# A change to a kernel

A Trainium2 kernel in Tile. Each change is traced through the code before it is run; then its result is given, and at the end why.

## The inputs

From the reference program:

~~~python
D_MODEL = 1024
BATCH = 1
SEQ = 1024
DEPTH = 1
GRID_W = 64
HEAD_DIM = 64
N_Q_HEADS = 8
N_KV_HEADS = 2
GQA_GROUP = N_Q_HEADS // N_KV_HEADS
ATTN_WIDTH = N_Q_HEADS * HEAD_DIM
KV_WIDTH = N_KV_HEADS * HEAD_DIM
Q_BLOCK = 128
AXIAL_DIM = HEAD_DIM // 2
ROPE_THETA = 10000.0
CHUNK = 128
N_GROUPS = 8
GMLP_WIDTH = 512
GROUP_DIM = GMLP_WIDTH // N_GROUPS
N_BRANCHES = 2
EPS = 1e-6
IN_SIZES = (ATTN_WIDTH, KV_WIDTH, KV_WIDTH, ATTN_WIDTH,
            GMLP_WIDTH, GMLP_WIDTH, GMLP_WIDTH, N_BRANCHES * D_MODEL)
IN_WIDTH = sum(IN_SIZES)
IN_SPLITS = tuple(int(s) for s in np.cumsum(IN_SIZES)[:-1])
kernel_name = "hybrid_gqa_axialrope_gmlp_gated_merge"
_drawn_inputs = setup_inputs
def setup_inputs(seed: int = 0) -> dict:
    key = jax.random.key(seed)
    ks = jax.random.split(key, 16)
    L = DEPTH
    nrm = lambda k, shape, fan: jax.random.normal(k, shape, jnp.float32) * (fan ** -0.5)
    return {
        "x": jax.random.normal(ks[0], (BATCH, SEQ, D_MODEL), jnp.float32),
        "norm_gain": 1.0 + 0.05 * jax.random.normal(ks[1], (L, D_MODEL), jnp.float32),
        "w_in": nrm(ks[2], (L, D_MODEL, IN_WIDTH), D_MODEL),
        "q_gain": 1.0 + 0.05 * jax.random.normal(ks[3], (L, HEAD_DIM), jnp.float32),
        "k_gain": 1.0 + 0.05 * jax.random.normal(ks[4], (L, HEAD_DIM), jnp.float32),
        "w_proj_attn": nrm(ks[5], (L, ATTN_WIDTH, D_MODEL), ATTN_WIDTH),
        "ln_v_gain": 1.0 + 0.05 * jax.random.normal(ks[6], (L, GMLP_WIDTH), jnp.float32),
        "ln_v_bias": 0.02 * jax.random.normal(ks[7], (L, GMLP_WIDTH), jnp.float32),
        "w_spatial": nrm(ks[8], (L, N_GROUPS, CHUNK, CHUNK), CHUNK),
        "b_spatial": 1.0 + 0.05 * jax.random.normal(ks[9], (L, N_GROUPS, CHUNK), jnp.float32),
        "w_proj_gmlp": nrm(ks[10], (L, GMLP_WIDTH, D_MODEL), GMLP_WIDTH),
        "b_merge": 0.02 * jax.random.normal(ks[11], (L, N_BRANCHES, D_MODEL), jnp.float32),
        "w_out": nrm(ks[12], (L, D_MODEL, D_MODEL), D_MODEL),
        "final_gain": 1.0 + 0.05 * jax.random.normal(ks[13], (D_MODEL,), jnp.float32),
    }
def setup_inputs(seed=0):
    import zlib
    import numpy as np
    out = dict(_drawn_inputs(seed))
    spreads = {}
    factors = {'q_gain': 8.0,
     'k_gain': 8.0,
     'w_proj_attn': 3.203,
     'ln_v_gain': 5.473,
     'ln_v_bias': 29.435,
     'b_spatial': 5.721,
     'b_merge': 8.0}
    for name, (base, spread) in spreads.items():
        noise = np.random.default_rng([zlib.crc32(name.encode()), seed]).standard_normal(out[name].shape)
        drawn = base * np.exp(spread * noise) if base else spread * noise
        out[name] = __import__('jax').numpy.asarray(drawn.astype(out[name].dtype))
    for name, factor in factors.items():
        out[name] = (out[name] * factor).astype(out[name].dtype)
    return out
~~~

## The kernel

This version passes the check below.

~~~python
import math
from contextlib import ExitStack
import concourse.bass as bass
import concourse.tile as tile
from concourse import mybir
from concourse.masks import make_identity
from concourse._compat import with_exitstack
F32 = mybir.dt.float32
F32R = mybir.dt.float32r
F16 = mybir.dt.float16
AF = mybir.ActivationFunctionType
ALU = mybir.AluOpType
AX = mybir.AxisListType
P = 128
NT = 8
D = 1024
EPS = 1e-6
PSCALE = 32768.0
GELU_C = math.sqrt(2.0 / math.pi)
W_VIN, W_Q, W_KV, W_TR, W_PROJ, W_OUT = 0, 4, 8, 10, 38, 46
C_GAIN, C_BM, C_LNG, C_LNB, C_BSP, C_QG, C_QGS, C_KG, C_KGS, C_COS, C_SIN, C_END = (
    0, 8, 24, 28, 32, 544, 608, 672, 736, 800, 1312, 1824)
@with_exitstack
def hybrid_block_kernel(
    ctx: ExitStack,
    tc: tile.TileContext,
    x: bass.AP,
    xT: bass.AP,
    wall: bass.AP,
    cst: bass.AP,
    fgr: bass.AP,
    wsp: bass.AP,
    out: bass.AP,
):
    nc = tc.nc
    act, dve, pool, pe = nc.scalar, nc.vector, nc.gpsimd, nc.tensor
    sb = ctx.enter_context(tc.tile_pool(name="sb", bufs=1))
    ps = ctx.enter_context(tc.tile_pool(name="ps", bufs=1, space=bass.MemoryType.PSUM))
    BUFS = {"xh": 8, "xl": 8, "T16": 3, "P": 2, "p16": 2, "ptr": 4, "og": 2, "rB": 1}
    def t4(tag, name, dt=F32, shape=(P, 1024)):
        return sb.tile(list(shape), dt, tag=tag, bufs=BUFS[tag], name=name)
    def t2(name, dt=F32):
        return sb.tile([P, 512], dt, tag="t2", bufs=4, name=name)
    def t8(tag, bufs, name, dt=F32R):
        return sb.tile([P, 2, 1024], dt, tag=tag, bufs=bufs, name=name)
    def small(name, n=1):
        return sb.tile([P, n], F32, tag=f"sm{n}", bufs=8 if n == 1 else 3, name=name)
    def const(shape, name, dt=F32):
        return sb.tile(shape, dt, tag=name, bufs=1, name=name)
    def ps_s(name):
        return ps.tile([P, 1024], F32, tag="S", bufs=2, name=name)
    def ps_o(name):
        return ps.tile([P, 512], F32, tag="o", bufs=2, name=name)
    def ps_z(name):
        return ps.tile([P, 512], F32, tag="z", bufs=2, name=name)
    def ps_oz(i, name):
        return (ps_z if i % 2 else ps_o)(name)
    def H(h):
        return slice(512 * h, 512 * h + 512)
    def C(c):
        return slice(128 * c, 128 * c + 128)
    def heads(ap):
        return ap.rearrange("p (h d) -> p h d", d=64)
    mhalf = const([P, 16], "mhalf")
    dve.memset(mhalf, -0.5)
    warm = const([P, 1], "warm")
    act.activation(warm, mhalf[:, 0:1], AF.Exp)
    cs = const([P, C_BSP], "cs")
    gain = cs[:, C_GAIN:C_GAIN + 8]
    ident = t2("ident")[:, 0:P]
    make_identity(nc, ident)
    identr = const([P, P], "identr", F32R)
    dve.tensor_copy(identr, ident)
    ones = t2("ones")[:, 0:P]
    dve.memset(ones, 1.0)
    def hi_part(eng, hi, raw):
        if eng is pool:
            pool.tensor_scalar(out=hi, in0=raw, scalar1=1.0, scalar2=1.0, op0=ALU.mult, op1=ALU.mult)
        elif eng is act:
            act.copy(hi, raw)
        else:
            dve.tensor_copy(hi, raw)
    def split(hi, lo, raw, eng, eng_lo=dve):
        hi_part(eng, hi, raw)
        eng_lo.tensor_tensor(out=lo, in0=raw, in1=hi.bitcast(F32), op=ALU.subtract)
    def load_w(i, half):
        raw = sb.tile([P, 512], F32, tag="wraw", bufs=3, name=f"wraw{i}{half}")
        nc.sync.dma_start(out=raw, in_=wall[i, :, H(half)])
        return raw
    def stream_w(i, half, eng=pool, eng_lo=dve):
        raw = load_w(i, half)
        hi = sb.tile([P, 512], F32R, tag="wh", bufs=3, name=f"wh{i}{half}")
        lo = sb.tile([P, 512], F32R, tag="wl", bufs=3, name=f"wl{i}{half}")
        split(hi, lo, raw, eng, eng_lo)
        return hi, lo
    def power_rstd(dst, ssq, n, inv):
        dve.tensor_scalar(out=dst, in0=ssq, scalar1=inv, scalar2=EPS, op0=ALU.mult, op1=ALU.add)
        pool.tensor_tensor(out=dst, in0=dst, in1=mhalf[:, 0:n], op=ALU.pow)
    xh, xl = [], []
    xsq = t4("rB", "xsq")
    def load_x(dt):
        raw = t4("T16", f"xraw{dt}")
        hi = t4("xh", f"xh{dt}", F32R)
        lo = t4("xl", f"xl{dt}", F32R)
        for r in ([H(0), H(1)] if dt == 0 else [slice(0, 1024)]):
            nc.sync.dma_start(out=raw[:, r], in_=xT[C(dt), r])
        if dt == 0:
            nc.scalar.dma_start(out=cs, in_=cst[:, 0:C_BSP])
        for r in ([H(0), H(1)] if dt == 0 else [slice(0, 1024)]):
            act.activation(hi[:, r], raw[:, r], AF.Copy, scale=gain[:, dt:dt + 1])
            dve.scalar_tensor_tensor(out=lo[:, r], in0=raw[:, r], scalar=gain[:, dt:dt + 1], in1=hi[:, r].bitcast(F32),
                                     op0=ALU.mult, op1=ALU.subtract)
        xh.append(hi)
        xl.append(lo)
        return raw
    def add_square(dt, raw):
        if dt == 0:
            act.activation(xsq, raw, AF.Square)
        else:
            sq = t4("og", f"xsq{dt}")
            act.activation(sq, raw, AF.Square)
            pool.tensor_tensor(out=xsq, in0=xsq, in1=sq, op=ALU.add)
    def mm3(o, ah, al, bh, bl, start, stop):
        pe.matmul(o, ah, bh, start=start, stop=False)
        pe.matmul(o, ah, bl, start=False, stop=False)
        pe.matmul(o, al, bh, start=False, stop=stop)
    kvb = [ps_oz(b, f"kv{b}") for b in range(4)]
    for i in range(4):
        for j in range(2):
            dt = 2 * i + j
            raw = load_x(dt)
            if j == 0:
                wh, wl = stream_w(W_KV + i // 2, i % 2)
            r = slice(256 * j, 256 * j + 256)
            for tt in range(NT):
                o = kvb[tt // 2][:, 256 * (tt % 2):256 * (tt % 2) + 256]
                mm3(o, xh[dt][:, C(tt)], xl[dt][:, C(tt)], wh[:, r], wl[:, r],
                    dt == 0 and tt % 2 == 0, dt == 7 and tt % 2 == 1)
            add_square(dt, raw)
    kn = t4("T16", "kn")
    vn = t4("og", "vn")
    for b in range(4):
        src = kvb[b].rearrange("p (t e) -> p t e", e=256)
        r = slice(256 * b, 256 * b + 256)
        act.copy(kn[:, r].rearrange("p (t e) -> p t e", e=128), src[:, :, 0:128])
        dve.tensor_copy(vn[:, r].rearrange("p (t e) -> p t e", e=128), src[:, :, 128:256])
    def nat_weights(first, dts):
        ws = []
        for dt in dts:
            raw = load_w(first + dt // 2, dt % 2)
            if dt % 2 == 0:
                hi = t4("P" if dt < 4 else "p16", f"nh{first}{dt}", F32R)
                lo = t4("ptr", f"nl{first}{dt}", F32R)
            split(hi[:, H(dt % 2)], lo[:, H(dt % 2)], raw, pool)
            ws.append((hi[:, H(dt % 2)], lo[:, H(dt % 2)]))
        return ws
    def nat_group(name, g, ws):
        sp = ps_s(f"{name}{g}")
        for dt in range(8):
            for k in range(2):
                c = C(2 * g + k)
                mm3(sp[:, H(k)], xh[dt][:, c], xl[dt][:, c], ws[dt][0], ws[dt][1], dt == 0, dt == 7)
        return sp
    wv = nat_weights(W_VIN, range(8))
    ssp = ps_z("ssx")
    for tt in range(NT):
        pe.matmul(ssp[:, 2 * tt:2 * tt + 2], xsq[:, C(tt)], ones[:, 0:2], start=True, stop=True)
    rstd = const([P, NT], "rstd")
    power_rstd(rstd, ssp[:, 0:16].rearrange("p (t k) -> p t k", k=2)[:, :, 0], NT, 1.0 / D)
    bmh = const([P, 16], "bmh")
    dve.tensor_scalar(out=bmh, in0=cs[:, C_BM:C_BM + 16], scalar1=0.5, scalar2=None, op0=ALU.mult)
    rstdh = const([P, NT], "rstdh")
    dve.tensor_scalar(out=rstdh, in0=rstd, scalar1=0.5, scalar2=None, op0=ALU.mult)
    rsq = const([P, NT], "rsq")
    dve.tensor_tensor(out=rsq, in0=rstd, in1=rstd, op=ALU.mult)
    wsh = t4("og", "wsh", F32R)
    wsl = t4("og", "wsl", F32R)
    wsr = []
    for h in range(2):
        raw = sb.tile([P, 512], F32, tag="wraw", bufs=3, name=f"wspr{h}")
        wsr.append(raw)
        nc.sync.dma_start(out=raw, in_=wsp[:, H(h)])
        split(wsh[:, H(h)], wsl[:, H(h)], raw, pool)
    bsp = t2("bsp")
    nc.sync.dma_start(out=bsp, in_=cst[:, C_BSP:C_BSP + 512])
    bterm = const([P, 4, 128], "bterm")
    for h in range(2):
        pt = ps_o(f"wsum{h}")
        pe.matmul(pt, ones, wsr[h], start=True, stop=True)
        for t in (2 * h, 2 * h + 1):
            for g2 in range(2):
                rows = slice(64 * g2, 64 * g2 + 64)
                dve.scalar_tensor_tensor(
                    out=bterm[rows, t, :], in0=pt[rows, C(2 * (t % 2) + g2)], scalar=cs[rows, C_LNB + t:C_LNB + t + 1],
                    in1=bsp[rows, C(t)], op0=ALU.mult, op1=ALU.add)
    rB = t4("rB", "rB")
    for hh in range(2):
        dg = t2(f"dg{hh}")
        for k in range(4):
            tt = 4 * hh + k
            dve.tensor_scalar(out=dg[:, C(k)], in0=identr.bitcast(F32), scalar1=rstdh[:, tt:tt + 1], scalar2=None, op0=ALU.mult)
        pt = ps_oz(hh, f"rb{hh}")
        pe.matmul(pt, ones, dg, start=True, stop=True)
        act.copy(rB[:, H(hh)], pt)
    def gelu_of_half(w, t):
        act.activation(t, w, AF.Square, scale=2.0)
        pool.tensor_scalar(out=t, in0=t, scalar1=0.044715, scalar2=1.0, op0=ALU.mult, op1=ALU.add)
        pool.tensor_tensor(out=t, in0=t, in1=w, op=ALU.mult)
        act.activation(t, t, AF.Tanh, scale=2.0 * GELU_C)
        dve.scalar_tensor_tensor(out=t, in0=t, scalar=1.0, in1=w, op0=ALU.add, op1=ALU.mult)
    def v_post(c, w):
        g = t2(f"vg{c}")
        gelu_of_half(w, g)
        st = small(f"st{c}", 6)
        dve.bn_stats(st, g)
        mv = small(f"mv{c}", 2)
        dve.bn_aggr(mv, st)
        rs = small(f"rs{c}")
        power_rstd(rs, mv[:, 1:2], 1, 1.0)
        dve.tensor_scalar(out=g, in0=g, scalar1=mv[:, 0:1], scalar2=rs, op0=ALU.subtract, op1=ALU.mult)
        vh = sb.tile([P, 512], F32R, tag="wh", bufs=3, name=f"vh{c}")
        vl = sb.tile([P, 512], F32R, tag="wl", bufs=3, name=f"vl{c}")
        split(vh, vl, g, act)
        return vh, vl
    def spatial(c, vhl):
        vh, vl = vhl
        for hp in range(2):
            pt = ps_oz(hp, f"sp{c}{hp}")
            for k in range(2):
                t = 2 * hp + k
                r = slice(256 * t, 256 * t + 256)
                mm3(pt[:, 256 * k:256 * k + 256], vh[:, C(t)], vl[:, C(t)], wsh[:, r], wsl[:, r], True, True)
            p3 = pt.rearrange("p (k i) -> p k i", k=2)
            for g2 in range(2):
                rows = slice(64 * g2, 64 * g2 + 64)
                act.copy(vm[rows, 2 * hp:2 * hp + 2, C(c)], p3[rows, :, C(g2)])
    def head_norm(src, tmp, t0, n, name):
        act.activation(tmp, src, AF.Square)
        f = small(name, 16)
        f3 = f.rearrange("p (t h) -> p t h", t=n)
        bc = [P, n, 16 // n]
        dve.tensor_reduce(out=f, in_=heads(tmp), axis=AX.X, op=ALU.add)
        dve.tensor_tensor(out=f3, in0=f3, in1=rsq[:, t0:t0 + n, None].broadcast_to(bc), op=ALU.mult)
        power_rstd(f, f, 16, 1.0 / 64)
        dve.tensor_tensor(out=f3, in0=f3, in1=rstd[:, t0:t0 + n, None].broadcast_to(bc), op=ALU.mult)
        dve.tensor_tensor(out=heads(src), in0=heads(src), in1=f[:, :, None].broadcast_to([P, 16, 64]), op=ALU.mult)
    def rope(src, tmp, A, B, n, nh):
        for k in range(n if nh > 2 else nh):
            def pick(ap, shared):
                v = ap.rearrange("p (t h a b c) -> p t h a b c", t=n, h=nh, a=2, b=2)
                return v[:, k] if nh > 2 else v[:, :, k]
            s5, t5 = pick(src, False), pick(tmp, False)
            b5 = B.rearrange("p t (a b c) -> p t a b c", a=2, b=2)
            b5 = b5[:, k:k + 1] if nh > 2 else b5
            for b in range(2):
                pool.tensor_tensor(out=t5[:, :, :, b, :], in0=s5[:, :, :, 1 - b, :],
                                   in1=b5[:, :, :, b, :].broadcast_to([P, 8, 2, 16]), op=ALU.mult)
        s4 = src.rearrange("p (t h d) -> p t h d", t=n, h=nh)
        dve.tensor_tensor(out=s4, in0=s4, in1=A[:, :, None, :].broadcast_to([P, n, nh, 64]), op=ALU.mult)
        dve.tensor_tensor(out=src, in0=src, in1=tmp, op=ALU.add)
    def q_post(g, qst):
        tmp = t4("og", f"qtmp{g}")
        head_norm(qst, tmp, 2 * g, 2, f"qf{g}")
        rope(qst, tmp, Aq[:, 2 * g:2 * g + 2], Bq[:, 2 * g:2 * g + 2], 2, 8)
        q4 = qst.rearrange("p (t h d) -> p t h d", h=8, d=64)
        for k in range(2):
            tt = 2 * g + k
            qs = t4("ptr", f"qs{tt}", F32R).rearrange("p (h d) -> p h d", d=128)
            act.copy(qs[:, :, 0:64], q4[:, k])
            dve.tensor_tensor(out=qs[:, :, 64:128], in0=q4[:, k], in1=qs[:, :, 0:64].bitcast(F32), op=ALU.subtract)
            for hh in range(2):
                pt = ps_o(f"qtp{tt}{hh}").bitcast(F32R)
                for h in range(4):
                    pe.transpose(pt[:, C(h)], qs[:, 4 * hh + h, :], identr)
                for i in range(2):
                    act.copy(qT[2 * hh + i][:, :, C(tt)],
                             pt[:, 256 * i:256 * i + 256].bitcast(F32).rearrange("p (h t) -> p h t", t=128))
    vm = sb.tile([P, 4, 1024], F32, tag="vm", bufs=1, name="vm")
    vst = {}
    def v_group(g):
        sp = nat_group("v", g, wv)
        for k in range(2):
            c = 2 * g + k
            if c % 4 == 0:
                vst["t"] = t8("qT", 4, f"vst{c}", F32)
            vst[c] = vst["t"][:, c % 4 // 2, H(c % 2)]
            act.activation(vst[c], sp[:, H(k)], AF.Copy, scale=rstdh[:, c:c + 1])
    def v_finish(g):
        for c in (2 * g, 2 * g + 1):
            spatial(c, v_post(c, vst[c]))
    v_group(0)
    v_group(1)
    v_finish(0)
    ktmp = t4("T16", "ktmp")
    rtk = t8("qT", 4, "rtk", F32)
    tq = t4("T16", "tabq")
    tabq = [tq[:, H(i)] for i in range(2)]
    nc.sync.dma_start(out=rtk[:, 0, :], in_=cst[:, C_COS:C_END])
    gq = t2("gq")
    nc.sync.dma_start(out=gq[:, 0:256], in_=cst[:, C_QG:C_QG + 256])
    dve.tensor_scalar(out=gq[:, 0:128], in0=gq[:, 0:128], scalar1=0.125, scalar2=None, op0=ALU.mult)
    for tab, o in (((rtk[:, 1, H(0)], rtk[:, 1, H(1)]), 128), (tabq, 0)):
        for half in range(2):
            pool.tensor_tensor(
                out=heads(tab[half]), in0=heads(rtk[:, 0, H(half)]),
                in1=gq[:, None, o + 64 * half:o + 64 * half + 64].broadcast_to([P, 8, 64]),
                op=ALU.mult)
    Aq, Bq = (heads(t) for t in tabq)
    Ak, Bk = (heads(rtk[:, 1, H(i)]) for i in range(2))
    vS = sb.tile([P, 8, 2, 128], F32R, tag="vS", bufs=1, name="vS")
    kT = sb.tile([P, 4, 1024], F32R, tag="kT", bufs=1, name="kT")
    v3 = vn.rearrange("p (t e) -> p t e", e=128)
    pool.tensor_tensor(out=v3, in0=v3, in1=rstd[:, :, None].broadcast_to([P, 8, 128]), op=ALU.mult)
    v4 = vn.rearrange("p (t h d) -> p t h d", h=2, d=64)
    act.copy(vS[:, :, :, 0:64], v4)
    dve.tensor_tensor(out=vS[:, :, :, 64:128], in0=v4, in1=vS[:, :, :, 0:64].bitcast(F32), op=ALU.subtract)
    head_norm(kn, ktmp, 0, 8, "kf")
    rope(kn, ktmp, Ak, Bk, 8, 2)
    kr4 = kn.rearrange("p (t v d) -> p t v d", v=2, d=64)
    for tt in range(NT):
        kd = t2(f"kd{tt}", F32R).rearrange("p (v s e d) -> p v s e d", v=2, s=2, e=2)
        pt = ps_oz(tt, f"ktp{tt}").bitcast(F32R)
        for v in range(2):
            src = kr4[:, tt, v, None, :].broadcast_to([P, 2, 64])
            act.copy(kd[:, v, 0], src)
            dve.tensor_tensor(out=kd[:, v, 1], in0=src, in1=kd[:, v, 0].bitcast(F32), op=ALU.subtract)
            for s in range(2):
                pe.transpose(pt[:, C(2 * v + s)], kd[:, v, s].rearrange("p e d -> p (e d)"), identr)
        act.copy(kT[:, :, C(tt)], pt.bitcast(F32).rearrange("p (s k) -> p s k", k=128))
    v_group(2)
    v_finish(1)
    v_group(3)
    v_finish(2)
    wq = nat_weights(W_Q, range(8))
    qsts = {}
    qT = None
    for g in range(4):
        sp = nat_group("q", g, wq)
        if g == 0:
            v_finish(3)
            for t in range(4):
                m3 = vm[:, t, :].rearrange("p (c i) -> p c i", i=128)
                dve.scalar_tensor_tensor(out=m3, in0=m3, scalar=cs[:, C_LNG + t:C_LNG + t + 1],
                                         in1=bterm[:, t:t + 1, :].broadcast_to([P, 8, 128]),
                                         op0=ALU.mult, op1=ALU.add)
        qsts[g] = t4("T16", f"qst{g}")
        act.copy(qsts[g], sp)
        if g == 1:
            qT = [t8("qT", 4, f"qT{j}") for j in range(4)]
        if g:
            q_post(g - 1, qsts[g - 1])
    q_post(3, qsts[3])
    def z_mm(o, ws, h):
        for dt in range(8):
            wh, wl = ws[dt // 4]
            pe.matmul(o, wh[:, C(dt % 4)], xh[dt][:, H(h)], start=(dt == 0), stop=False)
            pe.matmul(o, wh[:, C(dt % 4)], xl[dt][:, H(h)], start=False, stop=False)
            pe.matmul(o, wl[:, C(dt % 4)], xh[dt][:, H(h)], start=False, stop=(dt == 7))
    def silu2(zp, h, name):
        w = t2(f"{name}w")
        dve.tensor_tensor(out=w, in0=zp, in1=rB[:, H(h)], op=ALU.mult)
        t = t2(f"{name}t")
        act.activation(t, w, AF.Tanh)
        dve.scalar_tensor_tensor(out=t, in0=t, scalar=1.0, in1=w, op0=ALU.add, op1=ALU.mult)
        return t
    def fill_u(et, h, ws):
        zp = ps_z(f"u{et}{h}")
        z_mm(zp, ws, h)
        w = t2(f"uw{et}{h}")
        dve.tensor_tensor(out=w, in0=zp, in1=rB[:, H(h)], op=ALU.mult)
        t = t2(f"ut{et}{h}")
        gelu_of_half(w, t)
        pool.tensor_tensor(out=vm[:, et, H(h)], in0=vm[:, et, H(h)], in1=t, op=ALU.mult)
    def fill_b(et, h, ws):
        zp = ps_z(f"gb{et}{h}")
        z_mm(zp, ws, h)
        t = silu2(zp, h, f"gb{et}{h}")
        pool.tensor_tensor(out=vm[:, et, H(h)], in0=vm[:, et, H(h)], in1=t, op=ALU.mult)
    og, gat = {}, {}
    def fill_a(et, h, ws):
        zp = ps_z(f"ga{et}{h}")
        z_mm(zp, ws, h)
        t = silu2(zp, h, f"ga{et}{h}")
        pool.tensor_tensor(out=t, in0=t, in1=og[et][:, H(h)], op=ALU.mult)
        if h == 0:
            gat[et] = t8("qT", 4, f"gat{et}")
        split(gat[et][:, 0, H(h)], gat[et][:, 1, H(h)], t, act)
    T16 = {}
    WENG = (act, pool)
    PLENG = (pool, pool, act, act)
    def scores(j, qt, h):
        sp = ps_s(f"s{j}{qt}{h}")
        v = j // 2
        qs = qT[j][:, h, C(qt)]
        for hf in range(2):
            pe.matmul(sp[:, H(hf)], qs, kT[:, 2 * v, H(hf)], start=True, stop=False)
            pe.matmul(sp[:, H(hf)], qs, kT[:, 2 * v + 1, H(hf)], start=False, stop=True)
        nm = small(f"nm{j}{qt}{h}")
        dve.tensor_reduce(out=nm, in_=sp, axis=AX.X, op=ALU.max, negate=True)
        Pt = t4("P", f"P{j}{qt}{h}")
        rsum = small(f"rsum{j}{qt}{h}")
        act.activation(Pt, sp, AF.Exp, bias=nm, accum_out=rsum)
        ri = small(f"ri{j}{qt}{h}")
        dve.tensor_scalar(out=ri, in0=rsum, scalar1=1.0 / PSCALE, scalar2=None, op0=ALU.mult)
        dve.reciprocal(ri, ri)
        p16 = t4("p16", f"p16{j}{qt}{h}", F16, (P, 2048))
        pool.tensor_scalar(out=p16[:, 0:1024], in0=Pt, scalar1=ri, scalar2=1.0, op0=ALU.mult, op1=ALU.mult)
        dve.scalar_tensor_tensor(out=p16[:, 1024:2048], in0=Pt, scalar=ri, in1=p16[:, 0:1024],
                                 op0=ALU.mult, op1=ALU.subtract)
        T = t4("T16", f"T{j}{qt}{h}", F16, (P, 16, 128))
        nc.sync.dma_start_transpose(T, p16)
        T16[j, qt, h] = T
    def mix(j, qt):
        v = j // 2
        ot = ps_o(f"o{j}{qt}")
        for a in range(2):
            ph = t4("ptr", f"ph{j}{qt}{a}", F32R).rearrange("p (k h q) -> p k h q", h=2, q=128)
            pl = t4("ptr", f"pl{j}{qt}{a}", F32R).rearrange("p (k h q) -> p k h q", h=2, q=128)
            for h in range(2):
                T = T16[j, qt, h]
                act.copy(ph[:, :, h, :], T[:, 4 * a:4 * a + 4, :])
                hi_part(PLENG[2 * a + h], pl[:, :, h, :], T[:, 8 + 4 * a:12 + 4 * a, :])
            for k in range(4):
                kt = 4 * a + k
                for p, last in ((ph, False), (pl, kt == 7)):
                    pe.matmul(ot[:, 0:256], vS[:, kt, v, :], p[:, k].rearrange("p h q -> p (h q)"),
                              start=(kt == 0 and p is ph), stop=last)
        o2 = sb.tile([64, 256], F32, tag="o2", bufs=1, name=f"o2{j}{qt}")
        act.activation(o2, ot[64:128, 0:256], AF.Copy, scale=1.0 / PSCALE)
        if qt == 0:
            og[j] = t4("og", f"og{j}")
        for h in range(2):
            dve.scalar_tensor_tensor(out=og[j][64 * h:64 * h + 64, C(qt)], in0=ot[0:64, C(h)], scalar=1.0 / PSCALE,
                                     in1=o2[:, C(h)], op0=ALU.mult, op1=ALU.add)
    order = ["u0", "b0", "u1", "a0", "b1", "u2", "a1", "b2", "u3", "a2", "b3", "a3"]
    halves = [(o[0], int(o[1]), h) for o in order for h in range(2)]
    ramp = 3
    steps = len(halves) - ramp
    plan = {}
    last = 0
    for i, (k, et, h) in enumerate(halves[ramp:]):
        last = max(last, i * 32 // steps, 8 * et + 4 * h + 3 if k == "a" else 0)
        plan.setdefault(31 if i == steps - 1 else last, []).append((k, et, h))
    hs = [(j, qt, h) for j in range(4) for qt in range(NT) for h in range(2)]
    ws = {}
    base = {"a": 0, "u": 4, "b": 8}
    fill = {"a": fill_a, "u": fill_u, "b": fill_b}
    def run_fill(k, et, h):
        if h == 0:
            ws[k, et] = [stream_w(W_TR + base[k] + et, i, *WENG) for i in range(2)]
        fill[k](et, h, ws[k, et])
    ahead = 4
    for n in range(ahead):
        scores(*hs[n])
    for f in halves[:ramp]:
        run_fill(*f)
    for n in range(32):
        for m in (2 * n + ahead, 2 * n + ahead + 1):
            if m < 64:
                scores(*hs[m])
        mix(*hs[2 * n][:2])
        for f in plan.get(n, []):
            run_fill(*f)
    gmh = sb.tile([P, 4, 1024], F32R, tag="kT", bufs=1, name="gmh")
    gml = []
    for et in range(4):
        lo = t4("ptr", f"gml{et}", F32R)
        split(gmh[:, et, :], lo, vm[:, et, :], pool)
        gml.append(lo)
    y_hi = sb.tile([P, 4, 1024], F32, tag="vm", bufs=1, name="y47")
    ys = []
    for dt in range(8):
        gates = []
        for b in range(2):
            ws = [stream_w(W_TR + 12 + 8 * b + dt, i) for i in range(2)]
            zp = ps_s(f"g{b}{dt}")
            t = t4("T16", f"gg{b}{dt}")
            for h in range(2):
                z_mm(zp[:, H(h)], ws, h)
                dve.tensor_tensor(out=t[:, H(h)], in0=zp[:, H(h)], in1=rB[:, H(h)], op=ALU.mult)
            act.activation(t, t, AF.Tanh, bias=bmh[:, 8 * b + dt:8 * b + dt + 1])
            gates.append(t)
        y = t4(("P", "p16")[dt // 2], f"y{dt}") if dt < 4 else y_hi[:, dt - 4, :]
        for b in range(2):
            wh, wl = stream_w(W_PROJ + dt, b)
            yp = ps_s(f"y{b}{dt}")
            for h in range(2):
                for et in range(4):
                    if b == 0:
                        gh, gl = gat[et][:, 0, H(h)], gat[et][:, 1, H(h)]
                    else:
                        gh, gl = gmh[:, et, H(h)], gml[et][:, H(h)]
                    c = C(et)
                    pe.matmul(yp[:, H(h)], wh[:, c], gh, start=(et == 0), stop=False)
                    pe.matmul(yp[:, H(h)], wh[:, c], gl, start=False, stop=False)
                    pe.matmul(yp[:, H(h)], wl[:, c], gh, start=False, stop=(et == 3))
            dst = gates[1] if b else y
            for h in range(2):
                dve.scalar_tensor_tensor(out=dst[:, H(h)], in0=gates[b][:, H(h)], scalar=1.0, in1=yp[:, H(h)],
                                         op0=ALU.add, op1=ALU.mult)
        pool.tensor_tensor(out=y, in0=y, in1=gates[1], op=ALU.add)
        ys.append(y)
    yh, yl = [], []
    for dt in range(8):
        hi = t4("xh", f"yh{dt}", F32R)
        lo = t4("xl", f"yl{dt}", F32R)
        split(hi, lo, ys[dt], act)
        yh.append(hi)
        yl.append(lo)
    fg = t4("rB", "fg")
    nc.sync.dma_start(out=fg, in_=fgr)
    wo = []
    def load_wo(dt):
        if dt == 0:
            t = t8("vS", 1, "wo0")
            hl = t[:, 0, :], t[:, 1, :]
        elif dt == 1:
            hl = t4("og", "wo1h", F32R), t4("og", "wo1l", F32R)
        elif dt < 6:
            t = t8("qT", 4, f"wo{dt}")
            hl = t[:, 0, :], t[:, 1, :]
        else:
            if dt == 6:
                load_wo.t = sb.tile([P, 4, 1024], F32R, tag="kT", bufs=1, name="wo67")
            hl = load_wo.t[:, 2 * dt - 12, :], load_wo.t[:, 2 * dt - 11, :]
        for h in range(2):
            split(hl[0][:, H(h)], hl[1][:, H(h)], load_w(W_OUT + dt, h), pool)
        wo.append(hl)
    def out_mm(o, dt, tt, h):
        mm3(o, yh[dt][:, C(tt)], yl[dt][:, C(tt)], wo[dt][0][:, H(h)], wo[dt][1][:, H(h)], dt == 0, dt == 7)
    x_hi = [None]
    def finish(tt, halves):
        if tt < 4:
            xn = t4(("P", "p16")[tt // 2], f"xr{tt}")
        else:
            if tt == 4:
                x_hi[0] = sb.tile([P, 4, 1024], F32, tag="vm", bufs=1, name="xr47")
            xn = x_hi[0][:, tt - 4, :]
        nc.sync.dma_start(out=xn, in_=x[C(tt), :])
        for h in range(2):
            dve.scalar_tensor_tensor(out=xn[:, H(h)], in0=halves[h], scalar=0.5, in1=xn[:, H(h)],
                                     op0=ALU.mult, op1=ALU.add)
        sq = t4("T16", f"sq{tt}")
        ss = small(f"ss{tt}")
        act.activation(sq, xn, AF.Square, accum_out=ss)
        power_rstd(ss, ss, 1, 1.0 / D)
        dve.scalar_tensor_tensor(out=xn, in0=xn, scalar=ss, in1=fg, op0=ALU.mult, op1=ALU.mult)
        nc.sync.dma_start(out=out[C(tt), :], in_=xn)
    sps = [ps_s(f"wos{i}") for i in range(2)]
    banks = [s[:, H(h)] for s in sps for h in range(2)] + [ps_oz(i, f"wo{i}") for i in range(4)]
    for dt in range(8):
        load_wo(dt)
        for tt in range(4):
            for h in range(2):
                out_mm(banks[2 * tt + h], dt, tt, h)
    for tt in range(4):
        finish(tt, [banks[2 * tt], banks[2 * tt + 1]])
    for tt in range(4, 8):
        sp = ps_s(f"wo{tt}")
        for h in range(2):
            for dt in range(8):
                out_mm(sp[:, H(h)], dt, tt, h)
        finish(tt, [sp[:, H(0)], sp[:, H(1)]])
def _layout(a):
    import numpy as np
    f = np.float32
    x = a["x"][0]
    w = a["w_in"][0]
    def nat(cols, per):
        m = w[:, cols].reshape(8 // per, per, 128, -1).transpose(0, 2, 1, 3)
        return m.reshape(8 // per, 128, 1024)
    tr = np.concatenate([w[:, 768:1792], w[:, 2304:4864]], axis=1)
    tr = tr.reshape(8, 128, 28, 128).transpose(2, 1, 0, 3).reshape(28, 128, 1024)
    pj = np.stack([a["w_proj_attn"][0], a["w_proj_gmlp"][0]])
    pj = pj.reshape(2, 4, 128, 8, 128).transpose(3, 2, 0, 1, 4).reshape(8, 128, 1024)
    wall = np.concatenate([nat(slice(1792, 2304), 2), nat(slice(0, 512), 2), nat(slice(512, 768), 4),
                           tr, pj, a["w_out"][0].reshape(8, 128, 1024)])
    t = np.arange(1024)
    inv = f(10000.0) ** (-np.arange(0, 32, 2, dtype=f) / f(32))
    ra = (t // 64).astype(f)[:, None] * inv
    ca = (t % 64).astype(f)[:, None] * inv
    cos = np.concatenate([np.cos(ra), np.cos(ra), np.cos(ca), np.cos(ca)], axis=1)
    sin = np.concatenate([-np.sin(ra), np.sin(ra), -np.sin(ca), np.sin(ca)], axis=1)
    cos, sin = (m.astype(f).reshape(8, 128, 64).transpose(1, 0, 2).reshape(128, 512) for m in (cos, sin))
    def swap(g):
        return g.reshape(2, 2, 16)[:, ::-1].reshape(64)
    def rep(v):
        return np.broadcast_to(v, (128,) + v.shape).reshape(128, -1)
    qg, kg = a["q_gain"][0], a["k_gain"][0]
    bs = np.repeat(a["b_spatial"][0].reshape(4, 2, 128), 64, axis=1).transpose(1, 0, 2).reshape(128, 512)
    cst = np.concatenate([
        a["norm_gain"][0].reshape(8, 128).T, a["b_merge"][0].reshape(16, 128).T,
        a["ln_v_gain"][0].reshape(4, 128).T, a["ln_v_bias"][0].reshape(4, 128).T, bs,
        rep(qg), rep(swap(qg)), rep(kg), rep(swap(kg)), cos, sin], axis=1)
    wsp = a["w_spatial"][0].transpose(2, 0, 1).reshape(128, 1024)
    arrays = [x, x.T, wall, cst, rep(a["final_gain"]), wsp]
    return [np.ascontiguousarray(v) for v in arrays]
_NAMES = ["x", "xT", "wall", "cst", "fgr", "wsp"]
def kernel(**inputs):
    import numpy as _np
    import concourse.bacc as _bacc
    import concourse.tile as _tile
    from concourse import mybir as _mybir
    from concourse.bass_utils import run_bass_kernel_spmd as _run
    ins = {k: _np.asarray(v) for k, v in inputs.items()}
    nc = _bacc.Bacc("TRN2", target_bir_lowering=False, num_devices=1, dynamic_dma_scratch_size=1024)
    arrays, args = {}, []
    for name, a in zip(_NAMES, _layout(ins)):
        arrays[f"in_{name}_dram"] = a
        args.append(nc.dram_tensor(f"in_{name}_dram", a.shape, _mybir.dt.from_np(a.dtype), kind="ExternalInput").ap())
    args.append(nc.dram_tensor("out_0_dram", (1024, 1024), _mybir.dt.float32, kind="ExternalOutput").ap())
    with _tile.TileContext(nc, schedule_with_timeline_sim=True) as tc:
        hybrid_block_kernel(tc, *args)
    r = _run(nc, [arrays], core_ids=[0])
    return r.results[0]["out_0_dram"].reshape(1, 1024, 1024)
~~~

## The check

Each version is built for the chip and then run in the instruction-level simulator with its race detector on. The run must end, and the outputs must be finite and agree with the reference within bounds. A version can fail by a data race, a semaphore race, a deadlock, NaN or inf, wrong values, a read of memory that it has not written, or a refusal by the build. The simulator fills memory that was never written with NaN and refuses most reads of bytes that still belong to an earlier tile. Tile gives a tile its slot at its first write; tiles of one tag take their slots in the order in which the code first writes them, while other ready work may be reordered; a deadlock over slots is found when the kernel is built.

## Change 1, to the kernel above

~~~diff
--- before.py
+++ after.py
@@ -16,6 +16,7 @@
 D = 1024
 EPS = 1e-6
 PSCALE = 32768.0
+VSCALE = 16384.0
 GELU_C = math.sqrt(2.0 / math.pi)
 W_VIN, W_Q, W_KV, W_TR, W_PROJ, W_OUT = 0, 4, 8, 10, 38, 46
 C_GAIN, C_BM, C_LNG, C_LNB, C_BSP, C_QG, C_QGS, C_KG, C_KGS, C_COS, C_SIN, C_END = (
@@ -36,7 +37,7 @@
     act, dve, pool, pe = nc.scalar, nc.vector, nc.gpsimd, nc.tensor
     sb = ctx.enter_context(tc.tile_pool(name="sb", bufs=1))
     ps = ctx.enter_context(tc.tile_pool(name="ps", bufs=1, space=bass.MemoryType.PSUM))
-    BUFS = {"xh": 8, "xl": 8, "T16": 3, "P": 2, "p16": 2, "ptr": 4, "og": 2, "rB": 1}
+    BUFS = {"xh": 8, "xl": 8, "T16": 4, "vS": 1, "P": 2, "p16": 2, "og": 2, "rB": 1}
     def t4(tag, name, dt=F32, shape=(P, 1024)):
         return sb.tile(list(shape), dt, tag=tag, bufs=BUFS[tag], name=name)
     def t2(name, dt=F32):
@@ -138,7 +139,7 @@
                     dt == 0 and tt % 2 == 0, dt == 7 and tt % 2 == 1)
             add_square(dt, raw)
     kn = t4("T16", "kn")
-    vn = t4("og", "vn")
+    vn = t4("T16", "vn")
     for b in range(4):
         src = kvb[b].rearrange("p (t e) -> p t e", e=256)
         r = slice(256 * b, 256 * b + 256)
@@ -150,9 +151,11 @@
             raw = load_w(first + dt // 2, dt % 2)
             if dt % 2 == 0:
                 hi = t4("P" if dt < 4 else "p16", f"nh{first}{dt}", F32R)
-                lo = t4("ptr", f"nl{first}{dt}", F32R)
-            split(hi[:, H(dt % 2)], lo[:, H(dt % 2)], raw, pool)
-            ws.append((hi[:, H(dt % 2)], lo[:, H(dt % 2)]))
+            if dt % 4 == 0:
+                lo = t8("ptr", 2, f"nl{first}{dt}")
+            l = lo[:, dt % 4 // 2, H(dt % 2)]
+            split(hi[:, H(dt % 2)], l, raw, pool)
+            ws.append((hi[:, H(dt % 2)], l))
         return ws
     def nat_group(name, g, ws):
         sp = ps_s(f"{name}{g}")
@@ -265,7 +268,9 @@
         q4 = qst.rearrange("p (t h d) -> p t h d", h=8, d=64)
         for k in range(2):
             tt = 2 * g + k
-            qs = t4("ptr", f"qs{tt}", F32R).rearrange("p (h d) -> p h d", d=128)
+            if k == 0:
+                qs2 = t8("ptr", 2, f"qs{g}")
+            qs = qs2[:, k, :].rearrange("p (h d) -> p h d", d=128)
             act.copy(qs[:, :, 0:64], q4[:, k])
             dve.tensor_tensor(out=qs[:, :, 64:128], in0=q4[:, k], in1=qs[:, :, 0:64].bitcast(F32), op=ALU.subtract)
             for hh in range(2):
@@ -307,13 +312,35 @@
                 op=ALU.mult)
     Aq, Bq = (heads(t) for t in tabq)
     Ak, Bk = (heads(rtk[:, 1, H(i)]) for i in range(2))
-    vS = sb.tile([P, 8, 2, 128], F32R, tag="vS", bufs=1, name="vS")
+    vS = sb.tile([P, 8, 2, 128], F16, tag="vS", bufs=1, name="vS")
     kT = sb.tile([P, 4, 1024], F32R, tag="kT", bufs=1, name="kT")
     v3 = vn.rearrange("p (t e) -> p t e", e=128)
     pool.tensor_tensor(out=v3, in0=v3, in1=rstd[:, :, None].broadcast_to([P, 8, 128]), op=ALU.mult)
+    vscr = t2("vscr")
+    vab, dgv, vinv = (vscr[:, C(i)] for i in range(3))
+    e2 = vscr[:, 384:448]
+    dve.tensor_reduce(out=vab, in_=vn.rearrange("p (t e) -> p e t", e=128), axis=AX.X, op=ALU.max,
+                      apply_absolute_value=True)
+    vmx = small("vmx")
+    pt = ps_o("vabT")
+    pe.transpose(pt[:, 0:P], vab, identr.bitcast(F32))
+    dve.tensor_reduce(out=vmx, in_=pt[:, 0:P], axis=AX.X, op=ALU.max)
+    dve.tensor_scalar(out=vmx, in0=vmx, scalar1=1e-30, scalar2=None, op0=ALU.max)
+    dve.tensor_scalar(out=dgv, in0=identr.bitcast(F32), scalar1=vmx, scalar2=None, op0=ALU.mult)
+    pt = ps_z("vmxB")
+    pe.matmul(pt[:, 0:P], ones, dgv, start=True, stop=True)
+    dve.reciprocal(vinv, pt[:, 0:P])
+    dve.tensor_tensor(out=e2, in0=identr[:, 0:64].bitcast(F32), in1=identr[:, 64:128].bitcast(F32), op=ALU.add)
+    dve.tensor_tensor(out=vab.rearrange("p (v d) -> p v d", v=2), in0=pt[:, 0:P].rearrange("p (v d) -> p v d", v=2),
+                      in1=e2[:, None, :].broadcast_to([P, 2, 64]), op=ALU.mult)
+    vsc = const([P, 2], "vsc")
+    dve.tensor_reduce(out=vsc, in_=vab.rearrange("p (v d) -> p v d", v=2), axis=AX.X, op=ALU.add)
+    dve.tensor_scalar(out=vsc, in0=vsc, scalar1=1.0 / (PSCALE * VSCALE), scalar2=None, op0=ALU.mult)
+    pool.tensor_tensor(out=v3, in0=v3, in1=vinv[:, None, :].broadcast_to([P, 8, 128]), op=ALU.mult)
     v4 = vn.rearrange("p (t h d) -> p t h d", h=2, d=64)
-    act.copy(vS[:, :, :, 0:64], v4)
-    dve.tensor_tensor(out=vS[:, :, :, 64:128], in0=v4, in1=vS[:, :, :, 0:64].bitcast(F32), op=ALU.subtract)
+    act.activation(vS[:, :, :, 0:64], v4, AF.Copy, scale=VSCALE)
+    dve.scalar_tensor_tensor(out=vS[:, :, :, 64:128], in0=v4, scalar=VSCALE, in1=vS[:, :, :, 0:64],
+                             op0=ALU.mult, op1=ALU.subtract)
     head_norm(kn, ktmp, 0, 8, "kf")
     rope(kn, ktmp, Ak, Bk, 8, 2)
     kr4 = kn.rearrange("p (t v d) -> p t v d", v=2, d=64)
@@ -381,13 +408,13 @@
         zp = ps_z(f"ga{et}{h}")
         z_mm(zp, ws, h)
         t = silu2(zp, h, f"ga{et}{h}")
-        pool.tensor_tensor(out=t, in0=t, in1=og[et][:, H(h)], op=ALU.mult)
+        dve.scalar_tensor_tensor(out=t, in0=t, scalar=vsc[:, et // 2:et // 2 + 1], in1=og[et][:, H(h)],
+                                 op0=ALU.mult, op1=ALU.mult)
         if h == 0:
             gat[et] = t8("qT", 4, f"gat{et}")
         split(gat[et][:, 0, H(h)], gat[et][:, 1, H(h)], t, act)
     T16 = {}
     WENG = (act, pool)
-    PLENG = (pool, pool, act, act)
     def scores(j, qt, h):
         sp = ps_s(f"s{j}{qt}{h}")
         v = j // 2
@@ -407,31 +434,23 @@
         pool.tensor_scalar(out=p16[:, 0:1024], in0=Pt, scalar1=ri, scalar2=1.0, op0=ALU.mult, op1=ALU.mult)
         dve.scalar_tensor_tensor(out=p16[:, 1024:2048], in0=Pt, scalar=ri, in1=p16[:, 0:1024],
                                  op0=ALU.mult, op1=ALU.subtract)
-        T = t4("T16", f"T{j}{qt}{h}", F16, (P, 16, 128))
-        nc.sync.dma_start_transpose(T, p16)
-        T16[j, qt, h] = T
+        if h == 0:
+            T16[j, qt] = sb.tile([P, 2, 16, 128], F16, tag="ptr", bufs=2, name=f"T{j}{qt}")
+        nc.sync.dma_start_transpose(T16[j, qt][:, h], p16)
     def mix(j, qt):
         v = j // 2
         ot = ps_o(f"o{j}{qt}")
-        for a in range(2):
-            ph = t4("ptr", f"ph{j}{qt}{a}", F32R).rearrange("p (k h q) -> p k h q", h=2, q=128)
-            pl = t4("ptr", f"pl{j}{qt}{a}", F32R).rearrange("p (k h q) -> p k h q", h=2, q=128)
-            for h in range(2):
-                T = T16[j, qt, h]
-                act.copy(ph[:, :, h, :], T[:, 4 * a:4 * a + 4, :])
-                hi_part(PLENG[2 * a + h], pl[:, :, h, :], T[:, 8 + 4 * a:12 + 4 * a, :])
-            for k in range(4):
-                kt = 4 * a + k
-                for p, last in ((ph, False), (pl, kt == 7)):
-                    pe.matmul(ot[:, 0:256], vS[:, kt, v, :], p[:, k].rearrange("p h q -> p (h q)"),
-                              start=(kt == 0 and p is ph), stop=last)
+        T = T16[j, qt]
+        for kt in range(8):
+            for p in range(2):
+                pe.matmul(ot[:, 0:256], vS[:, kt, v, :], T[:, :, 8 * p + kt, :],
+                          start=(kt == 0 and p == 0), stop=(kt == 7 and p == 1))
         o2 = sb.tile([64, 256], F32, tag="o2", bufs=1, name=f"o2{j}{qt}")
-        act.activation(o2, ot[64:128, 0:256], AF.Copy, scale=1.0 / PSCALE)
+        act.copy(o2, ot[64:128, 0:256])
         if qt == 0:
             og[j] = t4("og", f"og{j}")
         for h in range(2):
-            dve.scalar_tensor_tensor(out=og[j][64 * h:64 * h + 64, C(qt)], in0=ot[0:64, C(h)], scalar=1.0 / PSCALE,
-                                     in1=o2[:, C(h)], op0=ALU.mult, op1=ALU.add)
+            dve.tensor_tensor(out=og[j][64 * h:64 * h + 64, C(qt)], in0=ot[0:64, C(h)], in1=o2[:, C(h)], op=ALU.add)
     order = ["u0", "b0", "u1", "a0", "b1", "u2", "a1", "b2", "u3", "a2", "b3", "a3"]
     halves = [(o[0], int(o[1]), h) for o in order for h in range(2)]
     ramp = 3
@@ -464,9 +483,10 @@
     gmh = sb.tile([P, 4, 1024], F32R, tag="kT", bufs=1, name="gmh")
     gml = []
     for et in range(4):
-        lo = t4("ptr", f"gml{et}", F32R)
-        split(gmh[:, et, :], lo, vm[:, et, :], pool)
-        gml.append(lo)
+        if et % 2 == 0:
+            lo = t8("ptr", 2, f"gml{et}")
+        split(gmh[:, et, :], lo[:, et % 2, :], vm[:, et, :], pool)
+        gml.append(lo[:, et % 2, :])
     y_hi = sb.tile([P, 4, 1024], F32, tag="vm", bufs=1, name="y47")
     ys = []
     for dt in range(8):
@@ -512,8 +532,7 @@
     wo = []
     def load_wo(dt):
         if dt == 0:
-            t = t8("vS", 1, "wo0")
-            hl = t[:, 0, :], t[:, 1, :]
+            hl = t4("vS", "wo0h", F32R), t4("T16", "wo0l", F32R)
         elif dt == 1:
             hl = t4("og", "wo1h", F32R), t4("og", "wo1l", F32R)
         elif dt < 6:
~~~

### Trace

1. Hunks in order.
 - `VSCALE` added. `BUFS`: T16 3→4, a `vS` entry, `ptr` dropped.
 - `vn` moves from tag og to T16.
 - `nat_weights`: low parts in `t8("ptr", 2)`, four half-rows per tile.
 - `q_post`: one `qs2` per pair of token tiles.
 - `vS` becomes F16; a per-channel maximum chain is added (`vscr`, `vmx`, `vsc`, banks `vabT` and `vmxB`).
 - `fill_a` multiplies by `vsc`.
 - `scores`/`mix`: T goes in tag ptr, matmuls read it directly, the copies `ph`/`pl` go.
 - `gml` in t8 pairs. `load_wo(0)` takes one vS and one T16 slot.

2. Space, per partition. T16 grows 12→16 KiB. `vS` was 8·2·128·4 = 8192 bytes and is now 4096, and `wo0h` is 4096 too. ptr stays at 2·8192 = 4·4096. Total: xh+xl 65536, T16 16384, P, p16 and og 8192 each, ptr 16384, rB 4096, t2 8192, qT 32768, vS 4096, kT and vm 16384 each, wraw/wh/wl 18432, o2 1024, which is 224256. Added are bterm 2048, identr 512, cs 128 and about 900 bytes of small tiles with 32-byte rounding, giving about 227870. The Trainium skill gives 224 KiB active per partition; less the kernel's 1024-byte scratch that is 228352. It fits by a few hundred bytes, and the net change is only `vsc`.

3. Is the T16 tag circular? First writes: xraw0..7, kn, vn, tq, ktmp, qst0... Four slots hold kn, vn, tq, ktmp. qst0 needs one of kn, vn and ktmp free; kn and ktmp end by the key loop and vn ends with `vS`, none of which needs q work. tq lives to `q_post(3)`, leaving three slots for qst. At the end, `wo0l` follows the last `gg` and keeps one slot until out tile 7, while `sq` turns over the other three. No cycle.

4. Is ptr circular around q? `nl` for W_Q takes both slots until `nat_group("q", 3)`, while `qs0` is written in code before groups 2 and 3. Group 2 needs an S slot freed by qst0's copy, group 3 one freed by qst1's copy. Neither needs `q_post(0)`, so the PE can do group 3, the slots free, and `qs0` follows. `qs2` is assigned at k=0 and read at k=0,1 in the same call: bound.

5. Does og still order? After xsq1..7, `wsh` and `wsl` take the two slots without waiting on vn; qtmp0 waits for `v_finish(3)`, which precedes it in data and needs no qtmp.

6. t2: `ones` now stays until `vmxB`, leaving three slots for bsp, dg0, dg1, vg0, vg1, gq, vscr, kd. bsp ends with bterm, dg with rB, vg with the split, gq with its tables. vscr ends with the scaling of `v3`, and the kd tiles follow. Apart from `ones`, whose last matmul reads `dgv` in vscr, nothing that frees one of these tiles waits for a later t2 tile.

7. The maximum chain. `vab[p,e]` is the absolute maximum over t of 8 values, first write to vscr. The transpose is fp32 into one bank of o, so `vmx[e]` is the maximum over all 1024 tokens, clamped at 1e-30. `dgv` is diag(vmx), all 128 columns written; `ones` times it puts vmx[e] on every partition of a z bank. `reciprocal` reads PSUM into SBUF, so the pool product reads SBUF only; GpSimd touches no PSUM. `e2[p,d]` is 1 where p mod 64 = d. The product into `vab` has one PSUM input; its WAR against the transpose is tracked. The add-reduce gives `vsc[p,v]` = vmx[64v + p mod 64], then times 2^-29. Every slice is written before it is read: 0:128, 128:256, 256:384, 384:448.

8. Does the scale match its use? `og[j]` row 64h+d belongs to kv head j//2, channel d, and `fill_a` takes column et//2 at partition 64h+d: vmx[64(et//2)+d]. Correct for et=0 (v=0), 2 and 3 (v=1). `og` has no other consumer. `vsc` is written long before the first `fill_a`.

9. Range. |v|/vmax·16384 is at most about 16384, within fp16; the residual is at most about 4. `p16` peaks at 32768. Products stay below 5.4e8 in fp32 PSUM. hi plus lo carries about 22 bits, and a value is lost only below 2^-24 against a channel peak of 16384. No inf, and no precision loss large enough for wrong values. vinv and vsc come from the same PSUM values, so any rounding there cancels.

10. Attention slots. One T is 2·16·128·2 = 8192 bytes, with two transposes writing h=0 and h=1; both go on the sync queue, so there is one transposing stream. `ahead = 4` heads fill pairs 0 and 1. At n=0, heads 4 and 5 need pair 0's slot, freed by `mix(0)`; that mix's matmuls need only T pair 0, `vS` and an o bank. At n=31 no score remains. The p16 tiles of heads 4 and 5 wait, holding two p16 slots that mix does not need.

11. Indices in mix. Block b of T is p16 columns 128b..: b=kt is hi, b=8+kt is lo, matched by `8 * p + kt`. Start at (0,0), stop at (7,1): 16 matmuls in one group, one bank, both operands F16. The moving operand is `[P,2,128]` with h stride 2048 elements, 256 columns, against a flat `[128,256]` output. Is the shape difference refused? The counts agree and a later dim is an element step along the partition, which the Trainium skill allows an operand; whether the builder insists on equal rank the skill does not say. It stays a small risk.

12. The tail of mix: rows 64:128 of `ot` are the low columns of vS, copied to o2, then added with one PSUM input to rows 0:64 and written to og at 64h. `start` covers all columns read, 0:256.

13. gml: tiles for et 0,1 and 2,3 in ptr after the last T pairs free; no index overlaps. `wo0h` waits for the last mix through vS.

14. No cycle, unwritten read or scale error has turned up. The riskiest new access is the two-head moving operand `T[:, :, 8 * p + kt, :]`, closed by both transposes writing `T16[j, qt][:, h]` in the same tile before mix. Remaining doubt is builder acceptance of that rank and of `apply_absolute_value`. The forecast is a pass.

Verdict before the run: it passes the check (chance of passing: 83 in 100).

### Result

The version passed the check.

## Why change 1 passed

A near version deadlocked:

~~~text
DeadlockException: Deadlock detected!
Tile wsl_437 (needed by I-441, InstTensorTensor from kernel.py::86) is waiting for a slot of tag 'og' of pool 'sb' (bufs=2); all of that tag's slots are held by vn_371, wsh_436.
Tile fg_5902 (needed by I-5903, InstDMACopy from kernel.py::531) is waiting for a slot of tag 'rB' of pool 'sb' (bufs=1); all of that tag's slots are held by rB_461.
Tile vabT_671 (needed by I-672, InstMatmult from kernel.py::326) is waiting for a slot of tag 'o' of pool 'ps' (bufs=2); all of that tag's slots are held by sp00_600, sp10_636.
[cut]
~~~

From that version to this one:

~~~diff
--- before.py
+++ after.py
@@ -140,5 +140,5 @@
             add_square(dt, raw)
     kn = t4("T16", "kn")
-    vn = t4("og", "vn")
+    vn = t4("T16", "vn")
     for b in range(4):
         src = kvb[b].rearrange("p (t e) -> p t e", e=256)
~~~

The easiest place to break is the slot order behind the maximum chain. `vn` is last read by the two writes of `vS`, and these now follow `vinv`, which needs `vabT` in tag o.

In the near version `vn` sat in og, which has two slots. The message shows `wsl_437` waiting while `vn_371` and `wsh_436` hold og, and `vabT_671` waiting while `sp00_600` and `sp10_636` hold o. The code supplies the remaining edges. `spatial` multiplies by `wsl`, so those o banks cannot be finished and copied into `vm`. `vabT` then gets no bank, `vinv` is not computed, `vn` is not released, and `wsl` waits for ever. The `fg_5902` line is likely a downstream wait.

`vn = t4("T16", "vn")` cuts this loop. `wsh` and `wsl` follow the `xsq` tiles in og, so both `spatial` calls finish and free o. In T16 the four slots take `kn`, `vn`, `ktmp` and `tq`, none of which waits for `vn` to go.

The kernel before the change also kept `vn` in og. There its release needed only `rstd` and the `vS` copies; the PSUM bank behind `rstd`, `ssx` in tag z, does not wait for `wsl`.

The deciding rule is the task's slot rule (first write, code order), and the message confirms it.

The trace in hindsight. The forecast was right. Step 5 decided it, with "`wsh` and `wsl` take the two slots without waiting on vn", but it did not say why waiting would close a loop. Step 7 put `vabT` in "one bank of o" without asking who holds o, namely `sp00` and `sp10`.

Step 5 is false in "which precedes it in data": `q_post(0)` reads nothing that `v_finish(3)` writes; the order comes from code order and the og slots held by `wsh` and `wsl`.

The space sum of step 2 recounts correctly.

The result settles step 11's doubt about operand rank and step 14's about `apply_absolute_value`, for this builder and simulator; on a chip, not run.

To carry over. When a new step between a tile's write and its last read needs a PSUM bank, follow who holds that bank's tag and whether those holders need a tile queued behind the first one in its own tag.
